# A change to a kernel

A Trainium2 kernel in Tile. Each change is traced through the code before it is run; then its result is given, and at the end why.

## The inputs

From the reference program:

~~~python
D_MODEL = 2048
BATCH = 1
SEQ = 256
DEPTH = 2
N_META = 16
N_MIXERS = 2
N_RWKV = (DEPTH + 1) // 2
N_GLA = DEPTH // 2
D_FF = 4 * D_MODEL
NORM_EPS = 1e-6
RW_HEAD = 64
RW_HEADS = D_MODEL // RW_HEAD
RW_DECAY_LORA = 96
RW_AAA_LORA = 96
RW_MV_LORA = 64
RW_GATE_LORA = 256
RW_GN_EPS = 64e-5
GLA_HEADS = 4
GLA_DK = D_MODEL // 2
GLA_DV = D_MODEL
GLA_HK = GLA_DK // GLA_HEADS
GLA_HV = GLA_DV // GLA_HEADS
GLA_GATE_LORA = 16
GLA_TAU = 16.0
GLA_CHUNK = 64
GLA_HEAD_EPS = 1e-5
GLA_IN = 2 * GLA_DK + 2 * GLA_DV + GLA_GATE_LORA
kernel_name = 'meta_rwkv7_gla_sqrelu_hybrid'
_drawn_inputs = setup_inputs
def setup_inputs(seed: int = 0) -> dict:
    key = jax.random.key(seed)
    ks = iter(jax.random.split(key, 48))
    f32 = jnp.float32
    D = D_MODEL
    def nrm(shape, scale):
        return jax.random.normal(next(ks), shape, f32) * scale
    def unif(shape, lo, hi):
        return jax.random.uniform(next(ks), shape, f32, lo, hi)
    return {
        'x': nrm((BATCH, SEQ, D), 1.0),
        'meta': nrm((N_META, D), 1.0),
        'norm_mix': 1.0 + nrm((DEPTH, D), 0.05),
        'norm_mlp': 1.0 + nrm((DEPTH, D), 0.05),
        'norm_f': 1.0 + nrm((D,), 0.05),
        'mlp_w1': nrm((DEPTH, D, D_FF), D ** -0.5),
        'mlp_w2': nrm((DEPTH, D_FF, D), D_FF ** -0.5),
        'rw_mix': unif((N_RWKV, 6, D), 0.0, 1.0),
        'rw_w_rkv': nrm((N_RWKV, 3, D, D), D ** -0.5),
        'rw_w0': unif((N_RWKV, D), -6.0, -0.5),
        'rw_w1': nrm((N_RWKV, D, RW_DECAY_LORA), D ** -0.5),
        'rw_w2': nrm((N_RWKV, RW_DECAY_LORA, D), 0.5 * RW_DECAY_LORA ** -0.5),
        'rw_a0': nrm((N_RWKV, D), 0.1),
        'rw_a1': nrm((N_RWKV, D, RW_AAA_LORA), D ** -0.5),
        'rw_a2': nrm((N_RWKV, RW_AAA_LORA, D), RW_AAA_LORA ** -0.5),
        'rw_v0': nrm((N_RWKV - 1, D), 0.1),
        'rw_v1': nrm((N_RWKV - 1, D, RW_MV_LORA), D ** -0.5),
        'rw_v2': nrm((N_RWKV - 1, RW_MV_LORA, D), RW_MV_LORA ** -0.5),
        'rw_g1': nrm((N_RWKV, D, RW_GATE_LORA), D ** -0.5),
        'rw_g2': nrm((N_RWKV, RW_GATE_LORA, D), RW_GATE_LORA ** -0.5),
        'rw_k_k': 0.85 + nrm((N_RWKV, D), 0.05),
        'rw_k_a': 1.0 + nrm((N_RWKV, D), 0.05),
        'rw_r_k': nrm((N_RWKV, RW_HEADS, RW_HEAD), 0.1),
        'rw_ln_w': 1.0 + nrm((N_RWKV, D), 0.05),
        'rw_ln_b': nrm((N_RWKV, D), 0.01),
        'rw_w_o': nrm((N_RWKV, D, D), D ** -0.5),
        'gla_w_in': nrm((N_GLA, D, GLA_IN), D ** -0.5),
        'gla_w_a2': nrm((N_GLA, GLA_GATE_LORA, GLA_DK), GLA_GATE_LORA ** -0.5),
        'gla_b_a': nrm((N_GLA, GLA_DK), 0.1),
        'gla_gn_w': 1.0 + nrm((N_GLA, GLA_DV), 0.05),
        'gla_w_o': nrm((N_GLA, GLA_DV, D), GLA_DV ** -0.5),
    }
def setup_inputs(seed=0):
    import zlib
    import numpy as np
    out = dict(_drawn_inputs(seed))
    spreads = {}
    factors = {'rw_w1': 3.741, 'rw_w2': 3.787, 'rw_ln_b': 8.0, 'gla_b_a': 3.003, 'gla_gn_w': 3.212}
    for name, (base, spread) in spreads.items():
        noise = np.random.default_rng([zlib.crc32(name.encode()), seed]).standard_normal(out[name].shape)
        drawn = base * np.exp(spread * noise) if base else spread * noise
        out[name] = __import__('jax').numpy.asarray(drawn.astype(out[name].dtype))
    for name, factor in factors.items():
        out[name] = (out[name] * factor).astype(out[name].dtype)
    return out
~~~

## The kernel

This version passes the check below. Parts that the changes do not touch are left out, as marked.

~~~python
from contextlib import ExitStack
import numpy as np
import concourse.bass as bass
import concourse.tile as tile
from concourse import mybir
from concourse._compat import with_exitstack
F32 = mybir.dt.float32
F32R = mybir.dt.float32r
AF = mybir.ActivationFunctionType
ALU = mybir.AluOpType
AX = mybir.AxisListType
PSUM = bass.MemoryType.PSUM
DRAM = bass.MemoryType.DRAM
P = 128
D = 2048
KT = D // P
NMETA = 16
SEQ = 256
T = NMETA + SEQ
TQ = 320
FF = 4 * D
NHB = FF // D
HEAD = 64
NG = 4
C = 64
NC4 = 4
DECAY = float(np.exp(-0.5))
NORM_EPS = 1e-6
GN_EPS = 64e-5
HK = 256
HV = 512
GH = 4
TAU = 16.0
HEAD_EPS = 1e-5
VEC = ["norm_mix0", "norm_mix1", "norm_mlp0", "norm_mlp1", "norm_f", "mix0", "mix1", "mix2", "mix3",
       "mix4", "mix5", "w0", "a0", "k_k", "k_a", "r_k", "ln_w", "ln_b", "gn_w"]
VI = {n: i for i, n in enumerate(VEC)}
class Kern:
    def __init__(self, ctx, tc, ap):
        self.ctx, self.tc, self.nc, self.ap = ctx, tc, tc.nc, ap
        self.cp = ctx.enter_context(tc.tile_pool(name="cp", bufs=1))
        self.wp = ctx.enter_context(tc.tile_pool(name="wp", bufs=1))
        self.ps = ctx.enter_context(tc.tile_pool(name="ps", bufs=1, space=PSUM))
        self.dp = ctx.enter_context(tc.tile_pool(name="dp", bufs=1, space=DRAM))
        self.uid = 0
        self.hp = ctx.enter_context(tc.tile_pool(name="hp", bufs=1))
        self.xp = ctx.enter_context(tc.tile_pool(name="xp", bufs=1))
        self.hres = self.t(self.hp, [P, KT, T], "hres")
        self.raw_bufs, self.hi_bufs = 3, 2
        self.split_parts = 1
    def nm(self, s):
        self.uid += 1
        return f"{s}_{self.uid}"
    def t(self, pool, shape, tag, bufs=1, dt=F32):
        return pool.tile(shape, dt, tag=tag, bufs=bufs, name=self.nm(tag))
    def xs(self, pool):
        if pool is not self.xp:
            return [self.t(pool, [P, 2, T], "x", KT, F32R) for _ in range(KT)]
        pairs = [self.t(pool, [P, 4, T], "x", KT // 2, F32R) for _ in range(KT // 2)]
        return [p[:, 2 * i : 2 * i + 2] for p in pairs for i in range(2)]
    def pt(self, tag, bufs):
        return self.ps.tile([P, 512], F32, tag=tag, bufs=bufs, name=self.nm(tag))
    def pj(self):
        return self.pt("pj", 2)
    def pm(self):
        return self.pt("pm", 1)
    def ptr(self):
        return self.pt("pt", 2)
    def pry(self):
        return self.pt("pry", 1)
    def pu(self):
        return self.pt("pu", 2)
    def vec(self, name, j):
        c = VI[name] * KT + j
        return self.vecs[:, c : c + 1]
    def consts(self):
# ... lines 77 to 79 left out
        self.ident = self.cst[:, 0:128]
        self.bones = self.cst[:, 128:256]
        self.ones = self.cst[:, 256:384]
        self.maskA = self.cst[:, 384:512]
        self.maskR = self.cst[:64, 512:576]
        self.cent = self.cst[:, 576:704]
        nv = len(VEC) * KT + 8
        self.vecs = self.t(self.cp, [P, nv], "vecs")
        nc.sync.dma_start(self.vecs, ap["vecs"])
        self.b_a = self.vecs[:, len(VEC) * KT :]
        self.omka = self.t(self.cp, [P, KT], "omka")
        c = VI["k_a"] * KT
# ... lines 92 to 96 left out
        for e in (NORM_EPS, GN_EPS, HEAD_EPS):
            x = self.t(self.cp, [P, 1], f"eps{len(self.eps)}")
            nc.vector.memset(x, e)
            self.eps[e] = x
# ... lines 101 to 114 left out
    def mm3(self, out, hi, lo, ws, xh, xl, first, last):
        nc = self.nc
        nc.tensor.matmul(out, hi[:, ws], xh, start=first, stop=False)
        nc.tensor.matmul(out, hi[:, ws], xl, start=False, stop=False)
        nc.tensor.matmul(out, lo[:, ws], xh, start=False, stop=last)
    def proj(self, srcs, x, n, off=0, bank=None):
        ps = bank() if bank else self.pj()
        nk = 8 * len(srcs)
        for i, s in enumerate(srcs):
            hi, lo = self.wload(s)
            for j in range(8):
                kt = 8 * i + j
                xt = x[kt]
                self.mm3(ps[:, :n], hi, lo, slice(j * P, (j + 1) * P), xt[:, 0, off : off + n],
                         xt[:, 1, off : off + n], kt == 0, kt == nk - 1)
        return ps[:, :n]
    def projw(self, srcs, x, off=0):
        nc = self.nc
        ps = self.pj()
        wide = ps.rearrange("p (a t) -> p a t", a=2)
        nk = 8 * len(srcs)
        for i, s in enumerate(srcs):
            hi, lo = self.wload(s)
# ... lines 138 to 143 left out
    def joined(self, pool, halves):
        nc = self.nc
        a, b = halves
        c = self.t(pool, [P, SEQ], "cj", 2)
        nc.scalar.copy(c, b)
        nc.vector.tensor_tensor(out=c, in0=a, in1=c, op=ALU.add)
        return c
    def addto(self, h, halves):
        for a in halves:
            self.nc.vector.tensor_tensor(out=h, in0=a, in1=h, op=ALU.add)
    def proj32(self, srcs, x, n):
        nc = self.nc
        ps = self.pj()
        for i, s in enumerate(srcs):
            with self.tc.high_priority(offset=2000):
                raw = self.t(self.wp, [P, 1024], "raw", self.raw_bufs)
                nc.sync.dma_start(raw, s)
            for j in range(8):
                kt = 8 * i + j
                nc.tensor.matmul(ps[:, :n], raw[:, j * P : (j + 1) * P], x(kt), start=kt == 0, stop=kt == 8 * len(srcs) - 1)
        return ps[:, :n]
    def rstd_from(self, pool, ss, n, scale, eps, tag, bufs=1):
        nc = self.nc
        r = self.t(pool, [P, n], tag, bufs)
        nc.scalar.activation(r, ss, AF.Ln, scale=scale, bias=self.eps[eps])
        nc.scalar.activation(r, r, AF.Exp, scale=-0.5)
        return r
    def prep(self, tmp, kt, h, gname, xt, acc, n):
        nc = self.nc
        g = self.vec(gname, kt)
        nc.scalar.mul(xt[:, 0, :n], h, g)
        nc.vector.scalar_tensor_tensor(out=xt[:, 1, :n], in0=h, scalar=g, in1=xt[:, 0, :n].bitcast(F32),
                                       op0=ALU.mult, op1=ALU.subtract)
        self.sqacc(tmp, kt, h, acc, n)
    def sqacc(self, tmp, kt, h, acc, n, bufs=1):
        nc = self.nc
        if kt == 0:
            nc.scalar.activation(acc[:, :n], h, AF.Square)
        else:
            sq = self.t(tmp, [P, T], "sq", bufs)
            nc.scalar.activation(sq[:, :n], h, AF.Square)
            nc.vector.tensor_tensor(out=acc[:, :n], in0=acc[:, :n], in1=sq[:, :n], op=ALU.add)
    def accstd(self, pool, acc, n, tag="acc", bufs=1):
        ss = self.pm()
        self.nc.tensor.matmul(ss[:, :n], self.ones, acc[:, :n], start=True, stop=True)
        return self.rstd_from(pool, ss[:, :n], n, 1.0 / D, NORM_EPS, tag, bufs)
    def mlp(self, layer, x, rstd, hres, off, done):
# ... lines 191 to 193 left out
        with ExitStack() as es:
            hp = es.enter_context(tc.tile_pool(name=f"hid{layer}", bufs=1, side="right", reuse_waits="tile"))
            def up(b):
                hid = []
                for f in range(KT):
                    src = [w1[b * KT + f, i] for i in range(2)]
                    ps = self.joined(hp, self.projw(src, x)) if n == SEQ else self.proj(src, x, n)
                    z = self.t(hp, [P, T], "z", 2)[:, :n]
                    nc.vector.scalar_tensor_tensor(out=z, in0=ps, scalar=0.0, in1=rstd, op0=ALU.max, op1=ALU.mult)
                    s = self.t(hp, [P, T], "s", 2)[:, :n]
                    nc.scalar.activation(s, z, AF.Square)
                    ht = self.t(hp, [P, 2, T], "h", 2 * KT, F32R)
                    nc.scalar.copy(ht[:, 0, :n], s)
                    nc.vector.tensor_tensor(out=ht[:, 1, :n], in0=s, in1=ht[:, 0, :n].bitcast(F32), op=ALU.subtract)
                    hid.append(ht)
                return hid
            def down(b, hid):
                for f in range(KT):
                    src = [w2[f, 2 * b + i] for i in range(2)]
                    self.addto(hres[:, f, off:], self.projw(src, hid) if n == SEQ else [self.proj(src, hid, n)])
                    if b == NHB - 1:
                        done(f)
# ... lines 216 to 221 left out
    def rwkv(self, done):
        nc, tc, ap = self.nc, self.tc, self.ap
        tt = lambda o, a, b, op=ALU.mult: nc.vector.tensor_tensor(out=o, in0=a, in1=b, op=op)
        hres = self.hres
        outer = ExitStack()
        rp = outer.enter_context(tc.tile_pool(name="rw", bufs=1, reuse_waits="tile"))
        gs = [self.t(rp, [P, T], f"gs{i}") for i in range(2)]
        cad = self.t(self.dp, [KT, P, 2 * T], "cad")
        bkd, ard = (self.t(self.dp, [5, P, KT, 2 * C], n) for n in ("bkd", "ard"))
        rr = [self.t(rp, [P, T], f"r{i}") for i in range(KT)]
        WC = self.t(rp, [P, KT, NC4], "WC")
        early = ExitStack()
        ep = early.enter_context(tc.tile_pool(name="early", bufs=1, side="right", reuse_waits="tile"))
        early2 = ExitStack()
        e2 = early2.enter_context(tc.tile_pool(name="early2", bufs=1, side="right", reuse_waits="tile"))
# ... lines 237 to 247 left out
        for kt in range(0, KT, 2):
            sq = acc if kt == 0 else self.t(ep, [P, 2, T], "bk", 2)
            nc.scalar.activation(sq, d[:, kt : kt + 2], AF.Square)
            if kt:
                tt(acc, acc, sq, ALU.add)
        ss = self.pm()[:, :T]
        for i in range(2):
            nc.tensor.matmul(ss, self.ones, acc[:, i], start=i == 0, stop=i == 1)
        rstd = self.rstd_from(ep, ss, T, 1.0 / D, NORM_EPS, "sq", 2)
        def mixed(o, kt, i):
            nc.vector.scalar_tensor_tensor(out=o, in0=d[:, kt], scalar=self.vec(f"mix{i}", kt), in1=hnp[:, kt, 1:],
                                           op0=ALU.mult, op1=ALU.add)
        def hl(mt, xm):
            nc.scalar.copy(mt[:, 0], xm)
            tt(mt[:, 1], xm, mt[:, 0].bitcast(F32), ALU.subtract)
        def mix1(i, mt, kt):
            xm = self.t(e2, [P, T], "xm", 2)
            mixed(xm, kt, i)
            hl(mt, xm)
        def mix(i, pool):
            out = [self.t(pool, [P, 2, T], "x", KT, F32R) for _ in range(KT)]
            for kt in range(KT):
                mix1(i, out[kt], kt)
            return out
        def mix32(i, pool):
            x = [self.t(pool, [P, 2, T], "x", KT) for _ in range(KT // 2)]
            for kt in range(KT):
                mixed(x[kt // 2][:, kt % 2], kt, i)
            return lambda kt: x[kt // 2][:, kt % 2]
        wr, wk, wv = (ap[f"w_rkv{i}"] for i in range(3))
        lw = ap["lora1"]
        pair = lambda w, f: [w[f, 0], w[f, 1]]
        NR = KT // 2
        om0 = self.t(ep, [P, KT], "om0")
# ... lines 282 to 284 left out
        xr = self.xs(self.xp)
        pss = [f()[:, :T] for f in (self.pj, self.pj, self.ptr, self.ptr, self.pm, self.pu, self.pry, self.pu)]
        for kt in range(KT):
            nc.vector.scalar_tensor_tensor(out=hnp[:, kt, 1:], in0=d[:, kt], scalar=self.vec("norm_mix0", kt),
# ... lines 289 to 299 left out
        for f in range(NR):
            nc.scalar.copy(rr[f], pss[f])
        xw = mix32(1, ep)
        xa = mix32(4, ep)
        tc.keep_in_program_order(nc.scalar.preload_act_table_set("sigmoid_and_others"))
        for f in (NR, NR + 1):
            nc.scalar.copy(rr[f], self.proj(pair(wr, f), xr, T))
        tw = self.t(e2, [P, T], "tw")
        nc.scalar.activation(tw, self.proj32(pair(lw, 0), xw, T), AF.Tanh)
        ta = self.t(e2, [P, T], "ta")
        nc.scalar.copy(ta, self.proj32(pair(lw, 1), xa, T))
        def lora(f):
            l2 = self.t(e2, [96, 2, P], "l2", 2)
            nc.sync.dma_start(l2, ap["lora2"][f])
            st = self.t(ep, [P, 2, T], "ca", 2)
            zw, za = self.pm(), self.pry()
            nc.tensor.matmul(zw[:, :T], l2[:, 0], tw[:96], start=True, stop=True)
            nc.tensor.matmul(za[:, :T], l2[:, 1], ta[:96], start=True, stop=True)
            sg = self.t(ep, [P, T], "iW", 2)
            nc.scalar.activation(sg, zw[:, :T], AF.Sigmoid, bias=self.vec("w0", f))
            nc.scalar.activation(st[:, 1], za[:, :T], AF.Sigmoid, bias=self.vec("a0", f))
            nc.vector.tensor_tensor_scan(out=st[:, 0], data0=m64, data1=sg, initial=0.0, op0=ALU.mult, op1=ALU.add)
            nc.sync.dma_start(cad[f], st.rearrange("p a t -> p (a t)"))
        xg = mix32(5, ep)
        for f in range(NR + 2, KT):
            nc.scalar.copy(rr[f], self.proj(pair(wr, f), xr, T))
            if f == NR + 2:
                for i in range(2):
# ... lines 328 to 331 left out
        tc.keep_in_program_order(nc.scalar.preload_act_table_set("natural_log_exp_and_others"))
        five = lambda x: x[:, :TQ].rearrange("p (c t) -> p c t", c=5)
        bks, ars = ([self.t(ep, [P, 5, 2, C], n, 2) for _ in range(2)] for n in ("bk", "ar"))
        kks, iWs = ([self.t(ep, [P, TQ], n, 2) for _ in range(2)] for n in ("kk", "iW"))
# ... lines 336 to 344 left out
        left = ExitStack()
        slot = lambda tag, n: self.t(self.wp if tag in ("hi", "lo", "raw") else self.xp if tag == "x" else lp, [P, n], tag,
                                     dict(ring=2, hi=2, lo=2, raw=self.raw_bufs, x=KT // 2)[tag])
        order = [(c, g) for g in range(4) for c in range(2)] + [(c, g) for c in (2, 3) for g in range(4)]
        order += [(4, g) for g in range(4)]
        loaded = []
        def uload(c, g):
            t = slot("ring", 1024).rearrange("p (a f n) -> p a f n", a=2, f=4)
            for i, d in enumerate((bkd, ard)):
                nc.sync.dma_start(t[:, i], d[c][:, 4 * g : 4 * g + 4])
            return t
        def more():
            if order:
                loaded.append((uload(*order[0]), *order.pop(0)))
        for f in range(KT):
            r = rr[f]
            bk, ar, kk, iW, kx, Wf = (b[f % 2] for b in (bks, ars, kks, iWs, kxs, Wfs))
            W = Wf[:, 1:]
            ps = self.proj(pair(wk, f), xk, T, bank=self.ptr if f % 2 else None)
            ca = self.t(ep, [P, 2, T], "ca", 2)
            nc.sync.dma_start(ca.rearrange("p a t -> p (a t)"), cad[f])
            sq = self.t(ep, [P, T], "sq", 2)
            nc.scalar.activation(W[:, :T], ca[:, 0], AF.Exp, scale=-DECAY)
            nc.scalar.activation(iW[:, :T], ca[:, 0], AF.Exp, scale=DECAY)
            nc.scalar.mul(kk[:, :T], ps, self.vec("k_k", f))
            nc.scalar.activation(sq, kk[:, :T], AF.Square)
            kn = kx[:, 0, :T]
            nc.scalar.activation(kn, ca[:, 1], AF.Identity, scale=self.vec("k_a", f), bias=self.omka[:, f : f + 1])
            ss = self.pm()[:, :T]
            nc.tensor.matmul(ss, self.bones, sq, start=True, stop=True)
            nc.scalar.activation(sq, ss, AF.Ln, bias=self.tiny)
            nc.scalar.activation(sq, sq, AF.Exp, scale=-0.5)
            tt(kn, ps, kn)
            nc.vector.scalar_tensor_tensor(out=kk[:, :T], in0=sq, scalar=1e12, in1=kk[:, :T], op0=ALU.min, op1=ALU.mult)
            tt(ar[:, :, 0], five(kk), five(Wf))
            nc.scalar.copy(ar[:, :, 0, 0], kk[:, ::C])
            tt(kx[:, 1, :T], kk[:, :T], ca[:, 1])
            tt(bk.rearrange("p c s t -> p s c t"), kx.rearrange("p s (c t) -> p s c t", c=5),
               five(iW).unsqueeze(1).to_broadcast([P, 2, 5, C]))
            nc.sync.dma_start(bkd[:, :, f].rearrange("c p n -> p c n"), bk.rearrange("p c s t -> p c (s t)"))
            tt(ar[:, :4, 1], r[:, : 4 * C].rearrange("p (c t) -> p c t", c=4), W[:, : 4 * C].rearrange("p (c t) -> p c t", c=4))
            tt(ar[:, 4, 1, : T - 4 * C], r[:, 4 * C :], W[:, 4 * C : T])
            nc.sync.dma_start(ard[:, :, f].rearrange("c p n -> p c n"), ar.rearrange("p c s t -> p c (s t)"))
            nc.vector.scalar_tensor_tensor(out=r, in0=r, scalar=self.vec("r_k", f), in1=kn, op0=ALU.mult, op1=ALU.mult)
            nc.scalar.copy(WC[:, f], W[:, C - 1 : 4 * C : C])
            if f == 3:
                xv = self.xs(self.xp)
                for kt in range(KT):
                    mix1(3, xv[kt], kt)
                early2.close()
                lp = left.enter_context(tc.tile_pool(name="rec0", bufs=1, reuse_waits="tile"))
                AMs = [self.t(lp, [P, 32, P], f"AM{c}") for c in range(2)]
                more()
                more()
        early.close()
        rec = ExitStack()
        kp = rec.enter_context(tc.tile_pool(name="rec", bufs=1, side="right", reuse_waits="tile"))
        AMs += [self.t(kp, [P, 32, P], f"AM{c}") for c in range(2, NC4)]
        AMr = self.t(kp, [64, 32, 64], "AMr")
        TA, X, T2 = (self.t(kp, [P, 32, 32], n) for n in ("TA", "X", "T2"))
        X4 = self.t(kp, [64, 16, 32], "X4")
        sb = self.t(kp, [P, KT, HEAD], "S")
        amof = lambda c: AMs[c] if c < NC4 else AMr
        def scores(t, c, g, bank):
            n = C if c < NC4 else 32
            pv = [bank().rearrange("p (h m) -> p h m", h=4)[: 2 * n, :, : 2 * n] for _ in range(2)]
            for p in range(4):
                for q in range(2):
                    rows = slice(64 * q, 64 * q + 64)
                    ar = t[rows, 1, p].rearrange("p (s t) -> p s t", s=2)[:, :, :n]
                    for u in range(2):
                        nc.tensor.matmul(pv[q][n * u : n * u + n, p], t[rows, 0, p, C * u : C * u + n], ar,
                                         start=True, stop=True)
            pe(0.95)
            return lambda: mask(c, g, pv, n)
        def mask(c, g, pv, n):
            mk = self.maskA if c < NC4 else self.maskR
            for q in range(2):
                dve(0.69 if c < NC4 else 0.41)
                tt(amof(c)[:, 8 * g + q : 8 * g + 8 : 2], pv[q], mk.unsqueeze(1).to_broadcast([2 * n, 4, 2 * n]))
        upd = lambda n: self.t(kp, [P, 256], "upd", 1)[:, :n]
        cost = lambda n: 0.155 + 0.00103 * n
        clock = [0.0, 0.0]
        todo = []
        def pe(us):
            clock[0] += us
            fill()
        def dve(us):
            clock[1] = max(clock) + us
        def fill(all=False):
            while todo:
                if todo[0][1] is None:
                    todo[0][1] = next(todo[0][0], "end")
                c = todo[0][1]
                if c == "end":
                    todo.pop(0)
                    continue
                if not all and clock[1] + c > clock[0]:
                    return
                clock[1] = max(clock[1], clock[0] - 2.0) + c
                todo[0][1] = None
        def eliminate(X, n, rows):
            k = rows.stop - rows.start
            x = X[rows]
            for s in range(1, n - 1):
                a, m = n - 1 - s, s
                yield 2 * cost(a * m)
                w = upd(a * m)[rows].rearrange("p (a b) -> p a b", a=a)
                tt(w, x[:, s + 1 : n, s : s + 1].to_broadcast([k, a, m]), x[:, s : s + 1, :m].to_broadcast([k, a, m]))
                tt(x[:, s + 1 : n, :m], x[:, s + 1 : n, :m], w, ALU.add)
        def invert(i):
            bands = [(2 * i + a, b) for a in range(2) for b in range(2)]
            diag = lambda c, u: AMs[c][64 + 32 * u : 96 + 32 * u, :, 32 * u : 32 * u + 32]
            halves = (slice(0, 16), slice(16, 32))
            for b, (c, u) in enumerate(bands):
                nc.scalar.copy(TA[32 * b : 32 * b + 32], diag(c, u))
            for k in halves:
                yield 0.7
                nc.vector.transpose(X[:, k], TA.rearrange("p h t -> p t h")[:, k])
            nc.gpsimd.memset(X.rearrange("p a b -> p (a b)")[:, ::33], 1.0)
            yield from eliminate(X, 32, slice(0, P))
            for k in halves:
                yield 0.7
                nc.vector.transpose(T2.rearrange("p h s -> p s h")[:, k], X.rearrange("p t s -> p s t")[:, k])
            for k in halves:
                yield 0.7
                nc.vector.transpose(TA.rearrange("p h t -> p t h")[:, k], X[:, k])
            for b, (c, u) in enumerate(bands):
                nc.scalar.copy(diag(c, u), TA[32 * b : 32 * b + 32])
            nc.scalar.copy(X[64:96], T2[0:32])
        def invert_short():
            a = AMr[32:64, :, 0:16].rearrange("p h t -> p t h")
            yield 0.7
            nc.vector.transpose(X4[32:64], a)
            nc.gpsimd.memset(X4[32:64].rearrange("p a b -> p (a b)")[:, ::33], 1.0)
            yield from eliminate(X4, 16, slice(32, 64))
            yield 0.7
            nc.vector.transpose(a, X4[32:64])
        def merge1(i, banks):
            for a in range(2):
                am, t11, qs, pq = AMs[2 * i + a], (X, T2)[a], (TA, X)[a], banks[a]()
                for h in range(32):
                    o, k = 32 * (h % 4), 32 * (h // 4)
                    nc.tensor.matmul(pq[o : o + 32, k : k + 32], am[64:96, h, 32:64], t11[64:96, h], start=True, stop=True)
                for j in range(4):
                    nc.scalar.copy(qs[96:128, j::4], pq[32 * j : 32 * j + 32, :256].rearrange("p (h t) -> p h t", h=8))
        def merge2(i, banks):
            for a in range(2):
                am, qs, pq = AMs[2 * i + a], (TA, X)[a], banks[a]()
                for h in range(32):
                    o, k = 32 * (h % 4), 32 * (h // 4)
                    nc.tensor.matmul(pq[o : o + 32, k : k + 32], qs[96:128, h], am[96:128, h, 32:64], start=True, stop=True)
                for j in range(4):
                    nc.scalar.copy(am[64:96, j::4, 32:64], pq[32 * j : 32 * j + 32, :256].rearrange("p (h t) -> p h t", h=8))
        half = lambda x: x.rearrange("p (h v) -> p h v", h=8)
        uvs, ras, bkts, rys, BKz, ARz, pSs = {}, {}, {}, {}, {}, {}, {}
        def geom(c):
            full = c < NC4
            n = C if full else 32
            lo, up = slice(0, n), slice(n, 2 * n)
            return full, n, C if full else T - NC4 * C, amof(c), lo, up, (up, lo)
        def bload(z, c):
            BKz[z] = slot("ring", 1024).rearrange("p (f n) -> p f n", f=8)
            nc.sync.dma_start(BKz[z], bkd[c][:, 8 * z : 8 * z + 8])
        def aload(z, c):
            ARz[z, c] = slot("x", 1024).rearrange("p (f n) -> p f n", f=8)
            nc.sync.dma_start(ARz[z, c], ard[c][:, 8 * z : 8 * z + 8])
        def centre(z, c, tags):
# ... lines 513 to 515 left out
            for i, x in enumerate(uv):
                uvs[z, c + i] = x
            if not full:
                nc.gpsimd.memset(uv[0][: 2 * n], 0.0)
            pvs = [self.ptr() for _ in range(2)]
            for j, pv in enumerate(pvs):
                for p in range(4):
                    nc.tensor.matmul(pv[:w, p * P : p * P + P], hres[:, 8 * z + 4 * j + p, c * C : c * C + w], self.cent,
                                     start=True, stop=True)
            pe(1.95)
            for i, x in enumerate(uv):
                for j, pv in enumerate(pvs):
                    nc.scalar.copy(x[:nr, 8 * j : 8 * j + 8], half(pv[i * C : i * C + nr]))
        def keys(z, c):
            bkts[z] = slot("lo", 1024).rearrange("p (f n) -> p f n", f=8)
            for j in range(2):
                pb = self.ptr()
                for p in range(4):
                    nc.tensor.transpose(pb[:, p * P : p * P + P], BKz[z][:, 4 * j + p], self.ident)
                nc.scalar.copy(bkts[z][:, 4 * j : 4 * j + 4], pb.rearrange("p (f n) -> p f n", f=4))
            pe(1.05)
        def sides(z, c):
            full, n, nr, am, lo, up, at = geom(c)
            ra, uv = ras[z, c], uvs[z, c]
            nc.scalar.mul(uv[up, 0::2], ra[at[0]], -1.0)
            dve(0.65)
            nc.vector.tensor_scalar(out=uv[up, 1::2], in0=ra[at[1]], scalar1=-1.0, scalar2=None, op0=ALU.mult)
        def inner1(z, c, i):
            full, n, nr, am, lo, up, at = geom(c)
            nc.tensor.matmul(ras[z, c][at[i % 2], i // 2], am[:n, 16 * z + i, :n], uvs[z, c][:n, i], start=i < 2,
                             stop=c == 0 and i > 13)
        def inner(z, c):
            ras[z, c] = half(self.pj())
            for i in range(16):
                inner1(z, c, i)
            pe(1.0)
        def state(z, c):
            full, n, nr, am, lo, up, at = geom(c)
            AR, ra = ARz[z, c], ras[z, c]
            ry = rys[z, c] = half((self.pry if z else self.pm)())
            def a_part(p, q):
                rows = slice(64 * q, 64 * q + 64)
                nc.tensor.matmul(ra[at[q], p], AR[rows, p, :n], sb[rows, 8 * z + p], start=False, stop=p == 7)
            def r_part(p, q):
                rows = slice(64 * q, 64 * q + 64)
                nc.tensor.matmul(ry[rows, p, :nr], sb[rows, 8 * z + p], AR[rows, p, C : C + nr], start=p == 0, stop=False)
# ... lines 562 to 565 left out
            else:
                for part in (a_part, r_part):
                    for p in range(8):
                        for q in range(2):
                            part(p, q)
            pe(1.1)
            sides(z, c)
        def solve(z, c):
            full, n, nr, am, lo, up, at = geom(c)
            uv, pu = uvs[z, c], half(self.pu())
            nu = n if full else 16
# ... lines 577 to 579 left out
            for p in range(8):
                for i in (2 * p, 2 * p + 1):
                    o = n * (1 - i % 2)
                    nc.tensor.matmul(pu[o : o + nu, p], am[up, 16 * z + i, :nu], uv[up, i], start=True, stop=True)
                for i in (2 * p, 2 * p + 1) if both else ():
                    inner1(z, c + 1, i)
            pe(1.1)
            nc.scalar.copy(uv[n : n + nu, 0::2], pu[n : n + nu])
            dve(0.65)
            nc.vector.tensor_copy(uv[n : n + nu, 1::2], pu[0:nu])
            if c == 3:
                for i in range(16):
                    inner1(z, 4, i)
                pe(1.0)
        def learn(z, c):
            uv, pS = uvs[z, c], half(self.pu())
            for i in range(16):
                k = slice(64 * (i % 2), 64 * (i % 2) + 64)
                nc.tensor.matmul(pS[k, i // 2], bkts[z][:, i // 2, k], uv[:, i], start=i < 2, stop=i > 13)
            s, w = sb[:, 8 * z : 8 * z + 8], WC[:, 8 * z : 8 * z + 8, c].unsqueeze(2).to_broadcast([P, 8, HEAD])
            pe(1.05)
            if c:
                dve(0.69)
                tt(s, pS, s, ALU.add)
            dve(0.69)
            tt(s, s if c else pS, w)
        def emit(z, c):
            full, n, nr, am, lo, up, at = geom(c)
            uv, ry = uvs[z, c], rys[z, c] if c else half((self.pry if z else self.pm)())
            for i in range(16):
                k = slice(64 * (i % 2), 64 * (i % 2) + 64)
                nc.tensor.matmul(ry[k, i // 2, :nr], uv[: 2 * n, i], am[: 2 * n, 16 * z + i, n : n + nr],
                                 start=c == 0 and i < 2, stop=i > 13)
            pe(1.05)
            nc.scalar.copy(hres[:, 8 * z : 8 * z + 8, c * C : c * C + nr], ry[:, :, :nr])
        gw = lambda f: AMs[0 if f < 15 else 1].rearrange("p a b -> p (a b)")[:, f % 15 * T : f % 15 * T + T]
        g2s = {}
        def gate(f):
            if f % 4 == 0:
                g2s[f // 4] = slot("raw", 1024).rearrange("p (f i n) -> p f i n", f=4, i=2)
                nc.sync.dma_start(g2s[f // 4], ap["g2"][f : f + 4].rearrange("f p i n -> p f i n"))
            pg = self.ptr()[:, :T]
            for i in range(2):
                nc.tensor.matmul(pg, g2s[f // 4][:, f % 4, i], gs[i], start=i == 0, stop=i == 1)
            pe(1.0)
            nc.scalar.copy(gw(f), pg)
        def bonus(f):
            dve(0.5)
            nc.vector.scalar_tensor_tensor(out=rr[f], in0=rr[f], scalar=self.vec("ln_b", f), in1=gw(f), op0=ALU.add,
                                           op1=ALU.mult)
        yo = []
        ys = {}
        def variance(f):
            sq = ys[f] = self.t(kp, [P, T], "ysq", 3)
            nc.scalar.activation(sq, hres[:, f], AF.Square)
            va = self.pm()[:, :T]
            nc.tensor.matmul(va, self.bones, sq, start=True, stop=True)
            nc.scalar.activation(sq, va, AF.Ln, scale=1.0 / HEAD, bias=self.eps[GN_EPS])
            nc.scalar.activation(sq, sq, AF.Exp, scale=-0.5)
        def scaled(f):
            sq = ys[f]
            nc.vector.scalar_tensor_tensor(out=sq, in0=hres[:, f], scalar=self.vec("ln_w", f), in1=sq, op0=ALU.mult,
                                           op1=ALU.mult)
            nc.sync.dma_start(hres[:, f], ap["hT"][:, f])
            tt(sq, sq, gw(f))
            tt(sq, sq, rr[f], ALU.add)
            nc.scalar.copy(yo[f][:, 0], sq)
        def low(f):
            tt(yo[f][:, 1], ys[f], yo[f][:, 0].bitcast(F32), ALU.subtract)
        srcs = [s for f in range(KT) for s in pair(wv, f)] + [ap["rw_oK"][k] for k in range(KT)]
        weights = []
        def ahead():
            if srcs:
                weights.append(self.wload(srcs.pop(0)))
        def v_proj(f):
            ps = self.pj()[:, :T]
            for i in range(2):
                hi, lo = weights.pop(0)
                for j in range(8):
                    if j == 3 and (f, i) != (KT - 1, 1):
                        ahead()
                    kt = 8 * i + j
                    self.mm3(ps, hi, lo, slice(j * P, j * P + P), xv[kt][:, 0], xv[kt][:, 1], kt == 0, kt == KT - 1)
                    yield
            nc.scalar.copy(hres[:, f], ps)
        def unit():
            m = scores(*loaded.pop(0), self.pu if len(order) % 2 else self.ptr)
            more()
            return m
        self.split_parts = 2
        ahead()
        with tc.manual_schedule(engines={mybir.EngineType.PE, mybir.EngineType.DVE}):
            later, when = [], 0
            at, step = dict(), 0
            for f in range(KT):
                for s in (4, 12) if f < 4 else (12,):
                    at[16 * f + s] = f
            mstep = None
            for f in range(KT):
                for _ in v_proj(f):
                    step += 1
                    pe(0.376)
                    if step % 8 == 4 and step < 16 * KT - 4:
                        dve(1.38)
                    for x in [x for x in later if x[0] <= step]:
                        later.remove(x)
                        x[1]()
                    if step in at:
                        later.append((step + 2, unit()))
                        if step % 16 == 12:
                            rk = (self.pry if f % 2 else self.pm)()[:, :T]
                            nc.tensor.matmul(rk, self.bones, rr[f], start=True, stop=True)
                            pe(0.66)
                            later.append((16 * f + 17, lambda f=f, rk=rk: (dve(0.44), tt(rr[f], rk, hres[:, f]))))
                    if step == 64:
                        later.append((68, lambda: todo.append([invert(0), None])))
                    if step > 68 and not todo and mstep is None:
                        mstep = step + 12
                    if step == mstep:
                        merge1(0, (self.ptr, self.ptr))
                        pe(1.4)
                    if mstep and step == mstep + 4:
                        merge2(0, (self.ptr, self.ptr))
                        pe(1.4)
                    if mstep and step == max(mstep + 6, 194):
                        todo.append([invert(1), None])
                    if step == 249:
                        bload(0, 0)
                        centre(0, 0, ("x", "x"))
                    if step == 252:
                        keys(0, 0)
            for x in later:
                x[1]()
            if mstep is None or mstep + 6 >= 16 * KT:
                raise RuntimeError(f"{mstep}")
            print("merge", mstep, clock)
            inner(0, 0)
            sides(0, 0)
            bload(1, 0)
            centre(1, 0, ("x", "x"))
            aload(0, 1)
            aload(1, 1)
            for c in range(5):
                if c:
                    state(0, c)
                    learn(1, c - 1)
                    emit(1, c - 1)
                    if c < 3:
                        aload(1, c + 1)
                if c < 3:
                    bload(0, c + 1)
                solve(0, c)
                if c:
                    state(1, c)
                else:
                    inner(1, 0)
                    sides(1, 0)
                if c < NC4:
                    keys(1, c)
                    learn(0, c)
                emit(0, c)
                solve(1, c)
                if c < 3:
                    bload(1, c + 1)
                    keys(0, c + 1)
                    if c:
                        aload(0, c + 1)
                if c == 0:
                    for z in range(2):
                        centre(z, 2, ("x", "hi"))
                if c == 1:
                    for f in range(8):
                        gate(f)
                    print("B1", clock, len(todo))
                    fill(True)
                    merge1(1, (self.ptr, self.ptr))
                    pe(1.4)
                    gate(8)
                    gate(9)
                    merge2(1, (self.ptr, self.ptr))
                    pe(1.4)
                    todo.append([invert_short(), None])
                if c == 2:
                    for z in range(2):
                        centre(z, 4, ("x",))
                    for f in range(10):
                        bonus(f)
                if c == 3:
                    fill(True)
                    aload(0, 4)
                    aload(1, 4)
            ahead()
            yo += self.xs(self.xp)
            gate(10)
            emit(1, 4)
            variance(0)
            gate(11)
            variance(1)
            gate(12)
            scaled(0)
            variance(2)
            gate(13)
            low(0)
            gate(14)
            gate(15)
            ahead()
            scaled(1)
            NB = 7
            pss = [b()[:, :T] for b in (self.pj, self.pj, self.ptr, self.ptr, self.pu, self.pu, self.pry)]
            for kt in range(KT):
                if kt + 3 < KT:
                    variance(kt + 3)
                if kt + 2 < KT:
                    if kt + 2 > 9:
                        bonus(kt + 2)
                    scaled(kt + 2)
                if kt + 1 < KT:
                    low(kt + 1)
                hi, lo = weights.pop(0)
                for f in range(NB):
                    self.mm3(pss[f], hi, lo, slice(f * P, f * P + P), yo[kt][:, 0], yo[kt][:, 1], kt == 0, kt == KT - 1)
                if kt < KT - 2:
                    ahead()
        rec.close()
        left.close()
        self.split_parts = 1
        for f in range(KT):
            ps = pss[f] if f < NB else self.proj(pair(ap["rw_o"], f), yo, T)
            tt(hres[:, f], ps, hres[:, f], ALU.add)
            done(f)
        outer.close()
    def gla(self, x, rstd, hres, done):
        nc, tc, ap = self.nc, self.tc, self.ap
        tt = lambda o, a, b, op=ALU.mult: nc.vector.tensor_tensor(out=o, in0=a, in1=b, op=op)
        es = ExitStack()
        gp = es.enter_context(tc.tile_pool(name="gla", bufs=1, side="right", reuse_waits="tile"))
        win = ap["gla_in"]
        pair = lambda f: [win[f, 0], win[f, 1]]
        gc = self.t(gp, [P, 832], "gc")
        nc.sync.dma_start(gc, ap["gcst"])
        mG = gc[:, 0:T]
        mk = [gc[:, 272:528], gc[:, 528:784], gc[:16, 784 : 784 + 48]]
        mk2 = self.t(gp, [16, 64], "mk2")
        nc.sync.dma_start(mk2, ap["gmask2"])
# ... lines 824 to 832 left out
        KX = [self.t(gp, [P, 2, ext[i]], f"KX{i}") for i in range(4)]
        for i in range(4):
            nc.gpsimd.memset(KX[i][:, :, NMETA + C * (i + 1) :], 0.0)
        VV = [[self.t(gp, [P, 3, HV], f"V{n}{i}", 1, F32R) for n in "hl"] for i in range(2)]
# ... lines 837 to 839 left out
        A = self.t(gp, [P, 3, 2, SEQ], "A", 1, F32R)
        nc.gpsimd.memset(A[:, 2].bitcast(F32), 0.0)
        def hl(h, l, src):
            nc.scalar.copy(h, src)
            tt(l, src, h.bitcast(F32), ALU.subtract)
        for hd in range(GH):
            Q = self.t(gp, [P, 2, SEQ], "Q", 2)
            pzs = []
            for dt in range(2):
                j = 2 * hd + dt
                pzs.append((self.pry if dt else self.pm)()[:, :T])
                nc.tensor.matmul(pzs[dt], wa2[:, j * P : (j + 1) * P], za, start=True, stop=True)
            for dt in range(2):
                j, pz = 2 * hd + dt, pzs[dt]
# ... lines 854 to 878 left out
                for i in range(4):
                    b0 = NMETA + C * i
                    kx = KX[i][:, dt]
                    cur, prv = slice(b0, b0 + C), slice(max(b0 - C, 0), b0)
                    tt(kx[:, cur], ks[:, cur], enb[:, cur])
                    tt(kx[:, prv], ks[:, prv], dec[:, prv])
                    if i:
                        nc.vector.tensor_scalar(out=kx[:, : prv.start], in0=KX[i - 1][:, dt, : prv.start],
                                                scalar1=eb[:, b0 - 1 : b0], scalar2=None, op0=ALU.mult)
            VH, VL = VV[hd % 2]
            for v in range(4):
# ... lines 890 to 930 left out
            hl(ah[:, 0], ah[:, 1], acc)
            ss = self.pry()
            for i in range(2):
                nc.tensor.matmul(ss[:, :SEQ], onesr, ah[:, i], start=i == 0, stop=i == 1)
# ... lines 935 to 950 left out
        for f in range(KT):
            self.addto(hres[:, f, NMETA:], self.projw([ap["gla_o"][f, i] for i in range(2)], oT))
            done(f)
        es.close()
@with_exitstack
def trunk(ctx, tc, ap):
    K = Kern(ctx, tc, ap)
    nc = tc.nc
    out, hres = ap["out"], K.hres
    st = {}
    def operand(gname, off, pool):
        def f(kt):
            if kt == 0:
                p = pool()
                st["x"] = K.xs(p)
                st["acc"] = K.t(K.sp, [P, T], "acc")
            K.prep(K.sp, kt, hres[:, kt, off:], gname, st["x"][kt], st["acc"], T - off)
        return f
    def x2():
        K.x2p = K.sp = ctx.enter_context(tc.tile_pool(name="x2", bufs=1, side="right", reuse_waits="tile"))
        return K.x2p
    K.rwkv(operand("norm_mlp0", 0, x2))
    rstd = K.accstd(K.sp, st["acc"], T)
    K.mlp(0, st["x"], rstd, hres, 0, operand("norm_mix1", 0, lambda: K.xp))
    rstd = K.accstd(K.sp, st["acc"], T)
    K.gla(st["x"], rstd, hres, operand("norm_mlp1", NMETA, lambda: K.xp))
    rstd = K.accstd(K.sp, st["acc"], SEQ)
    def last(kt):
        if kt == 0:
            st["acc"] = K.t(K.sp, [P, T], "acc")
        h = hres[:, kt, NMETA:]
        K.sqacc(K.sp, kt, h, st["acc"], SEQ)
        nc.scalar.mul(h, h, K.vec("norm_f", kt))
    K.mlp(1, st["x"], rstd, hres, NMETA, last)
    rstd = K.accstd(K.sp, st["acc"], SEQ)
    for a, b in ((0, 2), (2, 5), (5, 8), (8, 11), (11, 14), (14, 16)):
        h = hres[:, a:b, NMETA:]
        nc.vector.tensor_tensor(out=h, in0=h, in1=rstd[:, :SEQ].unsqueeze(1).to_broadcast([P, b - a, SEQ]), op=ALU.mult)
        nc.sync.dma_start(out[:, a:b], h)
def _tiles(w):
    k, f = w.shape
    return np.ascontiguousarray(w.reshape(k // 1024, 8, P, f // P, P).transpose(3, 0, 2, 1, 4)).reshape(
        f // P, k // 1024, P, 1024)
def _pad(w, cols):
    out = np.zeros((w.shape[0], cols), w.dtype)
    out[:, : w.shape[1]] = w
    return out
def _cols(v):
    return v.reshape(-1, P).T
def _consts():
    s, t = np.arange(C)[:, None], np.arange(C)[None, :]
    lt, le = (s < t).astype(np.float32), (s <= t).astype(np.float32)
    blk = lambda a, b: np.block([[a, b], [-a, b]])
    cst = np.zeros((P, 704), np.float32)
    cst[:, 0:128] = np.eye(P)
# ... lines 1006 to 1013 left out
    g[:, :T] = ((tok - NMETA) % C != 0) & (tok != 0)
    caus = (tok[:, None] <= (np.arange(SEQ) + NMETA)[None, :]).astype(np.float32)
    g[:, 272:528] = caus[0:128]
    g[:, 528:784] = caus[128:256]
    return cst, np.ascontiguousarray(m64), g, np.ascontiguousarray(caus[256:272, 192:256])
def kernel(**inputs):
# ... lines 1020 to 1054 left out
    ap = {k: nc.dram_tensor(k + "_d", v.shape, _mybir.dt.from_np(v.dtype), kind="ExternalInput").ap()
          for k, v in arr.items()}
    ap["out"] = nc.dram_tensor("out_d", (P, KT, n), F32, kind="ExternalOutput").ap()
# ... lines 1058 to 1060 left out
    o = r.results[0]["out_d"].transpose(1, 0, 2).reshape(D, n).T
    return np.ascontiguousarray(o)[None]
~~~

## The check

Each version is built for the chip and then run in the instruction-level simulator with its race detector on. The run must end, and the outputs must be finite and agree with the reference within bounds. A version can fail by a data race, a semaphore race, a deadlock, NaN or inf, wrong values, a read of memory that it has not written, or a refusal by the build. The simulator fills memory that was never written with NaN and refuses most reads of bytes that still belong to an earlier tile. Tile gives a tile its slot at its first write; tiles of one tag take their slots in the order in which the code first writes them, while other ready work may be reordered; a deadlock over slots is found when the kernel is built. The race detector takes semaphore waits and drains, with what follows from them, as order. Queue order serves between TensorE's matmuls and transposes, except in the row-tile case below; on another engine it does not order a compute instruction's write after an earlier compute instruction's read, whatever the distance. It also counts as data races, when nothing orders them, two engines on one PSUM bank and 32-partition quadrant, reads included; two matmuls from different row tiles of one tiling mode into one bank and quadrant; and two Pool instructions in which different Q7 cores both read or both write the same 16 partitions, the cores being counted from each operand's start partition. A wait on an engine's compute instruction covers its earlier compute instructions. Most reads of SBUF or PSUM bytes last written under another tensor's name are refused, padding included.

## Change 1, to the kernel above

~~~diff
--- before.py
+++ after.py
@@ -425,7 +425,7 @@
         upd = lambda n: self.t(kp, [P, 256], "upd", 1)[:, :n]
         cost = lambda n: 0.155 + 0.00103 * n
         clock = [0.0, 0.0]
-        todo = []
+        todo, slack = [], [0.6]
         def pe(us):
             clock[0] += us
             fill()
@@ -439,7 +439,7 @@
                 if c == "end":
                     todo.pop(0)
                     continue
-                if not all and clock[1] + c > clock[0]:
+                if not all and clock[1] + c > clock[0] + slack[0]:
                     return
                 clock[1] = max(clock[1], clock[0] - 2.0) + c
                 todo[0][1] = None
@@ -669,12 +669,8 @@
         self.split_parts = 2
         ahead()
         with tc.manual_schedule(engines={mybir.EngineType.PE, mybir.EngineType.DVE}):
-            later, when = [], 0
-            at, step = dict(), 0
-            for f in range(KT):
-                for s in (4, 12) if f < 4 else (12,):
-                    at[16 * f + s] = f
-            mstep = None
+            later, step, mstep = [], 0, None
+            at = [16 * f + s for f in range(KT) for s in ((4, 9, 14) if f < 2 else (4, 12) if f == 2 else (12,) if f > 3 else ())]
             for f in range(KT):
                 for _ in v_proj(f):
                     step += 1
@@ -686,14 +682,14 @@
                         x[1]()
                     if step in at:
                         later.append((step + 2, unit()))
-                        if step % 16 == 12:
-                            rk = (self.pry if f % 2 else self.pm)()[:, :T]
-                            nc.tensor.matmul(rk, self.bones, rr[f], start=True, stop=True)
-                            pe(0.66)
-                            later.append((16 * f + 17, lambda f=f, rk=rk: (dve(0.44), tt(rr[f], rk, hres[:, f]))))
-                    if step == 64:
-                        later.append((68, lambda: todo.append([invert(0), None])))
-                    if step > 68 and not todo and mstep is None:
+                        if step == 44:
+                            later.append((47, lambda: todo.append([invert(0), None])))
+                    if step % 16 == (14 if f < 2 else 12):
+                        rk = (self.pry if f % 2 else self.pm)()[:, :T]
+                        nc.tensor.matmul(rk, self.bones, rr[f], start=True, stop=True)
+                        pe(0.66)
+                        later.append((16 * f + 17, lambda f=f, rk=rk: (dve(0.44), tt(rr[f], rk, hres[:, f]))))
+                    if step > 48 and not todo and mstep is None:
                         mstep = step + 12
                     if step == mstep:
                         merge1(0, (self.ptr, self.ptr))
@@ -701,7 +697,7 @@
                     if mstep and step == mstep + 4:
                         merge2(0, (self.ptr, self.ptr))
                         pe(1.4)
-                    if mstep and step == max(mstep + 6, 194):
+                    if mstep and step == max(mstep + 6, 192):
                         todo.append([invert(1), None])
                     if step == 249:
                         bload(0, 0)
@@ -712,7 +708,7 @@
                 x[1]()
             if mstep is None or mstep + 6 >= 16 * KT:
                 raise RuntimeError(f"{mstep}")
-            print("merge", mstep, clock)
+            slack[0] = 0.25
             inner(0, 0)
             sides(0, 0)
             bload(1, 0)
@@ -750,7 +746,6 @@
                 if c == 1:
                     for f in range(8):
                         gate(f)
-                    print("B1", clock, len(todo))
                     fill(True)
                     merge1(1, (self.ptr, self.ptr))
                     pe(1.4)
~~~

### Trace

1. The hunks in order.
- `todo, slack = [], [0.6]` adds a one-element Python list.
- `fill` compares `clock[1] + c` with `clock[0] + slack[0]`. This moves where the elimination's instructions are emitted (tiles `TA`, `X`, `T2`, `X4`, `upd`, `AMs`, `AMr`).
- `at` turns from a dict into a list with other steps; `when` goes. This touches `ring` slots, the `ptr`/`pu` banks, and the masks into `AMs`.
- `invert(0)` is queued from step 44 for step 47, where it was queued at 64 for 68. The `rk` matmul leaves the `if step in at` block (banks `pm`/`pry`). The threshold becomes `step > 48`.
- The bound 194 for `invert(1)` becomes 192.
- One print becomes `slack[0] = 0.25`; the other goes.

2. Names. `fill` reads `slack[0]` from the enclosing `rwkv`, and `slack` is bound before any `pe` call. The assignment `slack[0] = 0.25` mutates an element, so no scope is altered. `when` has no other printed reader. The `at` used in `sides`, `inner1` and `state` is a local unpacked from `geom(c)`, not the outer one. `step in at` works on a list.

3. Number of units. For f = 0 and 1 the steps are 4, 9, 14, 20, 25, 30. For f = 2 they are 36, 44; f = 3 gives none; f = 4..15 gives 76, 92, ..., 252. That is 6 + 2 + 12 = 20. The old dict held 8 + 12 = 20, and `order` has 8 + 8 + 4 = 20 entries. `loaded.pop(0)` therefore never meets an empty list, and every score block is still computed.

4. Banks and ring for the closer units. Two `more()` calls leave `order` with 18 entries, so unit k sees 19 − k for k up to 19. Unit 1 (step 4) takes `ptr`, unit 2 (step 9) takes `pu`, unit 3 (step 14) takes `ptr` again. Masks come at 6, 11 and 16, so unit 1's two `ptr` tiles have their last reader emitted before unit 3's matmuls. The last pair closest together is 25 and 30, on `ptr` and `pu`, with masks at 27 and 32. Each `more()` follows the scores that read the ring slot it reuses, so the DMA waits on matmuls already ahead of it. The data of `bkd`/`ard` for all f was written in the earlier f loop, before `early.close()`.

5. Can a unit fall inside another's mask gap? The spacing is at least 5 and the gap is 2, so no.

6. The `rk` matmul outside the `at` test. Within iteration f, `step` runs 16f+1 to 16f+16. The test `step % 16 == (14 if f < 2 else 12)` is met once per f: 14, 30, 44, 60, 76, ..., 252. Step 60 (f = 3), which has no unit now, still gets its `rk`. The reader is at 16f + 17: 17, 33, 49, 65. `pm` is written at 14 and read at 17, then written at 44; `pry` is written at 30 and read at 33, then at 60. With one buffer each, no slot is requested while its reader lies ahead. The reader also uses `hres[:, f]`, copied at the end of `v_proj(f)`; that copy is emitted after step 16f+16 and before step 16f+17. For f = 15 the entry is due at 257 and runs in `for x in later`.

7. Does `invert(0)` start before its blocks are masked? It needs `AMs[0]` and `AMs[1]`, that is (0,g) and (1,g) for g = 0..3, which are the first eight entries of `order`. Unit 8 is at step 44. At that step `later.append((step + 2, unit()))` enters 46, then `(47, ...)` is appended. The mask is emitted at 46, the generator queued at 47, and its first `next` emits `nc.scalar.copy(TA...)` after all eight masks. Tile orders that ACT read behind the DVE writes.

8. Could `step > 48 and not todo` fire too early? The queue is filled at step 47, before the test at 49. The inversion costs 30 eliminations: sum of a·m is 31·465 − 9455 = 4960, so 2·(30·0.155 + 0.00103·4960) ≈ 19.5, plus 6·0.7 = 4.2, about 23.7 us. Two steps add 0.75 us to `clock[0]`, and slack adds 0.6, while `clock[1]` can lag by at most 2.0. The queue cannot be empty at 49. Even on an empty queue, all instructions of the inversion would have been emitted, since "end" comes only after the generator's last line.

9. Could `mstep` come too late and raise `RuntimeError`? Per 16 steps PE gains about 6.0 + 0.66 + 0.95 = 7.6 us, against fixed DVE work 2·1.38 + 2·0.69 + 0.44 = 4.6 us. That leaves about 3 us, so 23.7 us takes at most about 130 steps, from 47 to about 175, and `mstep` lies near 187 or earlier. The limit is `mstep + 6 < 256`. The start is 21 steps earlier than before and the slack only helps, so the limit is kept.

10. `invert(1)` at `max(mstep + 6, 192)`. It needs the (2,g) and (3,g) blocks, units 9 to 16, at steps 76 + 16·7 = 188 for the last, whose mask is at 190. Queueing at 192 still follows 190. `merge2(0)`, at `mstep + 4`, is emitted before `mstep + 6`, so `invert(1)` overwrites `TA`, `X`, `T2` only after their readers in program order.

11. Is there a deadlock if `merge1(0)` lands between a `ptr` unit and its mask? With `mstep` = 172, say, unit 15's two `pv` tiles hold both `ptr` slots, and the merge matmuls on PE wait for the DVE mask at 174. DVE work ahead of that mask would have to wait on a later PE instruction to close a cycle. `todo` is empty at that time. The weight loads come from `ahead()` at `j == 3`, emitted earlier, for a slot whose matmuls are already past; the inside of `wload` is left out. The mask needs only unit 15's own matmuls. No cycle closes.

12. Earlier emission by the slack. A piece of `invert` emitted sooner still follows its generator order, and `upd` with one buffer is used only by successive DVE instructions. The VectorE page in the Trainium skill warns that the drain does not secure same-engine reads after writes, but Tile inserts the waits for these tracked tiles.

13. Tail of the recurrence. `slack[0] = 0.25` precedes `inner(0, 0)`. `fill(True)` still empties the queue before `merge1(1, ...)`, and again at `c == 3` before chunk 4. While `invert(1)` is pending, `inner1` reads rows 0 to 63 of `AMs[2]`, whereas `diag` covers rows 64 to 127. The parts of `solve`, `state` and `centre` left out do not change in the diff.

14. Weighing. No new operand, tile, or engine appears; the change moves emission points. The riskiest access is ACT reading `AMs[1]` for `TA` at step 47, one step after its last mask, and `later.append((47, ...))` placed after the append of 46 closes it. The forecast is a pass, with the remaining doubt on slot cycles under the manual order.

Verdict before the run: it passes the check (chance of passing: 90 in 100).

### Result

The version passed the check. It also gave the right result on a Trainium2 chip.

## Why change 1 passed

A near version read memory that it had not written, or went out of bounds:

~~~text
RuntimeError: Attempt to read data for sbuf tensor AM3_532_3184 (id: 449) accessed memory that's potentially conflicting with
  - x_184_1128 (line 55, id: 170)
  - x_185_1129 (line 55, id: 171)
~~~

From that version to this one:

~~~diff
--- before.py
+++ after.py
@@ -698,5 +698,5 @@
                         merge2(0, (self.ptr, self.ptr))
                         pe(1.4)
-                    if mstep and step == mstep + 6:
+                    if mstep and step == max(mstep + 6, 192):
                         todo.append([invert(1), None])
                     if step == 249:
@@ -709,5 +709,4 @@
             if mstep is None or mstep + 6 >= 16 * KT:
                 raise RuntimeError(f"{mstep}")
-            print("merge", mstep, clock)
             slack[0] = 0.25
             inner(0, 0)
@@ -748,5 +747,4 @@
                     for f in range(8):
                         gate(f)
-                    print("B1", clock, len(todo))
                     fill(True)
                     merge1(1, (self.ptr, self.ptr))
~~~

The weak place is the start of `invert(1)`. Its first act is `nc.scalar.copy(TA[32 * b : 32 * b + 32], diag(c, u))`, which reads rows 64 to 127 of `AMs[2]` and `AMs[3]` over all 32 heads. Those bytes are first written by `mask`. The (3,g) blocks are units 13 to 16, at steps 140, 156, 172 and 188, so the last mask is emitted at step 190.

Queued at step s, the generator first advances in the `pe(0.376)` of step s + 1. `if mstep and step == max(mstep + 6, 192):` makes that step 193 or later.

The near version has `step == mstep + 6`. Its message names a read of `AM3` whose bytes conflict with two older `x` tiles: at least some of `AM3` had not yet been written by its masks. By the code that means mstep + 7 ≤ 190, so `mstep` is at most 183. The two versions differ before that point only in this line and prints, so here 192 is the bound that acts. Tile orders conflicting accesses in the sequence in which the code emits them; a read emitted before its write has no wait on that write. That rule follows from the code and the message. The kernel before had the same protection with 194, its last unit also being at 188.

The trace in hindsight. Step 10 decided it: last unit 188, mask 190, queue 192; the near run confirms that this bound is needed.

Step 14 is false: "ACT reading `AMs[1]` for `TA` at step 47, one step after its last mask". At step 47 the `pe(0.376)` precedes the append and no later `pe` follows in that step, so the copy is emitted in step 48, two steps after the mask at 46. It also ranks this above `AMs[3]`, the access that the near run broke.

Step 9's count was an estimate that leaves out lost gaps; the run shows no `RuntimeError`, and the message implies `mstep` at most 183. Step 11 rested on the left-out `wload`; the pass settles its slot doubt for the build.

To carry over. When a manual schedule starts a stage from a computed step, check that step against the emission of the last write the stage reads: making earlier work finish sooner can move the read ahead of that write unless a fixed lower bound holds it.
